# A change to a kernel

A Trainium2 kernel in Tile. Each change is traced through the code before it is run; then its result is given, and at the end why.

## The inputs

From the reference program:

~~~python
D_MODEL = 1024
BATCH = 1
SEQ = 512
DEPTH = 2
DEC_BATCH = 1
DEC_SEQ = 32
PAST_LEN = 128
CHUNK = 64
N_MIXERS = 2
N_CONV = (DEPTH + 1) // 2
N_ATTN = DEPTH // 2
N_HEADS = 8
HEAD_DIM = 64
V_DIM = 2 * HEAD_DIM
D_FF = 2816
CONV_WIDTH = 31
CONV_STATE = CONV_WIDTH - 1
Q_BLOCK = 128
EPS = 1e-6
FFN_RES = 0.5
kernel_name = "streaming_conformer_diffattn_hybrid"
_first_inputs = setup_inputs
~~~

The reference program's inputs, by name, type and shape:

~~~text
x_prompt: float32 [1, 512, 1024]
x_sample: float32 [1, 32, 1024]
cache_k: float32 [1, 1, 128, 16, 64]
cache_v: float32 [1, 1, 128, 8, 128]
state_conv: float32 [1, 1, 30, 1024]
ffn1_norm: float32 [2, 1024]
ffn1_w_gate: float32 [2, 1024, 2816]
ffn1_w_up: float32 [2, 1024, 2816]
ffn1_w_down: float32 [2, 2816, 1024]
mix_norm: float32 [2, 1024]
ffn2_norm: float32 [2, 1024]
ffn2_w_gate: float32 [2, 1024, 2816]
ffn2_w_up: float32 [2, 1024, 2816]
ffn2_w_down: float32 [2, 2816, 1024]
conv_w_pw1: float32 [1, 1024, 2048]
conv_b_pw1: float32 [1, 2048]
conv_w_dw: float32 [1, 31, 1024]
conv_b_dw: float32 [1, 1024]
conv_ln_g: float32 [1, 1024]
conv_ln_b: float32 [1, 1024]
conv_w_pw2: float32 [1, 1024, 1024]
conv_b_pw2: float32 [1, 1024]
attn_w_qkv: float32 [1, 1024, 3072]
attn_lambda_q1: float32 [1, 64]
attn_lambda_k1: float32 [1, 64]
attn_lambda_q2: float32 [1, 64]
attn_lambda_k2: float32 [1, 64]
attn_subln: float32 [1, 128]
attn_w_o: float32 [1, 1024, 1024]
final_norm: float32 [1024]
~~~

## The kernel

This version passes the check below. Parts that the changes do not touch are left out, as marked.

~~~python
import math
from contextlib import ExitStack
import concourse.bass as bass
import concourse.tile as tile
from concourse import mybir
from concourse._compat import with_exitstack
from concourse.masks import make_identity
F32 = mybir.dt.float32
F32R = mybir.dt.float32r
AF = mybir.ActivationFunctionType
ALU = mybir.AluOpType
AX = mybir.AxisListType
P = 128
NPR = 512
NSM = 32
T = NPR + NSM
HT = T // 2
DM = 1024
KD = DM // P
DFF = 2816
KF = DFF // P
NH = 8
PAST = 128
CW = 31
ST = CW - 1
UE = ST + NPR + ST + NSM
# ... lines 27 to 35 stand in the diff
V_FIN = 48
V_BPW1 = 56
V_BDW = 72
V_LNG = 80
# ... lines 40 to 47 left out
SCHED = {
    0: dict(s=((4.5, 6.5, 9), (5.5, 8.5, 16), (9.5, 15.5, 19), (20, 20, 27)), vt=13.5, pv=31,
            sm=(5.5, 11.5, 9.5, 15), n=((17.5, 22, 32.5), (34, 35.5, 46.5)), f=(3, 0, 1.5), w=(3, 0, 2.5)),
    1: dict(s=((6.5, 6.5, 10.5), (7, 9.5, 12), (9.5, 13, 19.5), (17, 23, 25)), vt=11.5, pv=31,
            sm=(7, 10.5, 14, 17), n=((19, 21, 30), (31, 38, 45)), f=(0, 1.5, 1.5), w=(0.5, 1, 4)),
    2: dict(s=((7, 7.5, 10), (8, 11.5, 14), (13, 13.5, 17), (12.5, 15.5, 17.5)), vt=9.5, pv=19.5,
# ... lines 54 to 65 left out
D_T = (0, 1, 2, 3)
P_T = (4, 5, 6, 7)
# ... lines 68 to 71 left out
def trunk_kernel(ctx, tc, xT, ckT, cv, stT, stP, wtp, vec, gu0, dn0, pw1, pw2, gu1, dn1,
                 gu2, dn2, qkv, wo, gu3, dn3, yT, kT, vT, cpT, csT):
    nc = tc.nc
    const = ctx.enter_context(tc.tile_pool(name="const", bufs=1))
    xp = ctx.enter_context(tc.tile_pool(name="xp", bufs=1))
    wraw = ctx.enter_context(tc.tile_pool(name="wraw", bufs=3))
    wsp = ctx.enter_context(tc.tile_pool(name="wsp", bufs=3))
    tp = ctx.enter_context(tc.tile_pool(name="tp", bufs=2))
    dr = ctx.enter_context(tc.tile_pool(name="dr", bufs=2, space=bass.MemoryType.DRAM))
    def f32(t):
        return t.bitcast(F32)
# ... lines 83 to 86 left out
    ones_d = const.tile([P, P], F32, name="ones_d")
# ... lines 88 to 97 left out
    lexp = const.tile([P, 2], F32, name="lexp")
    ngain = const.tile([P, V_FIN], F32, name="ngain")
    x = [xp.tile([P, T], F32, name=f"x{k}") for k in range(KD)]
    def vcol(c):
# ... lines 102 to 112 stand in the diff
        c = {"ring": ring, "ap": ap, "n": n, "uses": uses}
        rings[ring].append(c)
        return c
    def whole(c):
        items.append((len(units), None, 2))
        units.append({"chunk": c, "left": 2})
        return len(units) - 1
    def pair(pieces):
        for i in range(len(pieces)):
# ... lines 122 to 194 stand in the diff
        units[u].setdefault("pos", start)
# ... lines 196 to 208 stand in the diff
            nc.gpsimd.dma_start(out=c["t"].rearrange("p (a c) -> p a c", a=2), in_=c["add"], accum_op=ALU.add)
    def used(c):
        c["uses"] -= 1
        if c["uses"] == 0:
            load(c["ring"])
    def open_unit(u):
        hi = wsp.tile([P, WMAX], F32R, tag="whi", name="whi")
        lo = wsp.tile([P, WMAX], F32R, tag="wlo", name="wlo")
        units[u]["t"] = (hi, lo)
    def w_hi():
# ... lines 219 to 237 stand in the diff
    def at_unit():
        return items[pos["item"]][0] if pos["item"] < len(items) else len(units)
    def w_ahead(i):
        w_lo()
        while at_unit() <= min(i, len(units) - 1):
            w_split()
    def w_get(look=LOOK):
        i = pos["get"]
        pos["get"] += 1
# ... lines 247 to 275 stand in the diff
        wh, wl = hi[:, a:a + P], lo[:, a:a + P]
        for s in range(2):
            nc.tensor.matmul(out=ps[:, s, :HT], lhsT=wh, rhs=xh[:, s * HT:(s + 1) * HT],
                             start=first, stop=False)
        for s in range(2):
            nc.tensor.matmul(out=ps[:, s, :HT], lhsT=wh, rhs=xl[:, s * HT:(s + 1) * HT],
                             start=False, stop=False)
        for s in range(2):
            nc.tensor.matmul(out=ps[:, s, :HT], lhsT=wl, rhs=xh[:, s * HT:(s + 1) * HT],
                             start=False, stop=last)
    def pv(ps):
        return ps[:, :, :HT]
    xh, xl = {}, {}
    nst = {}
    def norm_tile(k, gc, split=True, sq=True):
        if split:
            h = xp.tile([P, T], F32R, tag=f"xh{k}", name=f"xh{k}")
            l = xp.tile([P, T], F32R, tag=f"xl{k}", name=f"xl{k}")
            nc.scalar.activation(out=h, in_=x[k], func=AF.Copy, scale=vcol(gc + k))
            nc.vector.scalar_tensor_tensor(out=l, in0=x[k], scalar=vcol(gc + k), in1=f32(h),
                                           op0=ALU.mult, op1=ALU.subtract)
            xh[k], xl[k] = h, l
        if sq:
            norm_sq(k)
    def norm_sq(k):
        if k == 0:
            nst["acc"] = tp.tile([P, T], F32, tag="acc", name="acc", bufs=1)
            nc.scalar.activation(out=nst["acc"], in_=x[k], func=AF.Square)
        else:
            sq = tp.tile([P, T], F32, tag="sq", name="sq", bufs=1)
            nc.scalar.activation(out=sq, in_=x[k], func=AF.Square)
            nc.vector.tensor_tensor(out=nst["acc"], in0=nst["acc"], in1=sq, op=ALU.add)
    xth, xtl = {}, {}
    def quarters(k, gc):
        h = xp.tile([P, T], F32R, tag=f"xh{k}", name=f"xh{k}")
        l = xp.tile([P, T], F32R, tag=f"xl{k}", name=f"xl{k}")
        g = vcol(gc + k)
        if k >= KD // 2:
            nc.scalar.activation(out=h, in_=x[k], func=AF.Copy, scale=g)
            nc.vector.scalar_tensor_tensor(out=l, in0=x[k], scalar=g, in1=f32(h), op0=ALU.mult, op1=ALU.subtract)
        else:
            d = tp.tile([P, T], F32, tag="u", name="xd")
            nc.vector.tensor_tensor(out=d[:, :HT], in0=x[k][:, :HT], in1=x[k][:, HT:], op=ALU.subtract)
            for c, src in ((slice(0, HT), x[k][:, :HT]), (slice(HT, T), d[:, :HT])):
                nc.scalar.activation(out=h[:, c], in_=src, func=AF.Copy, scale=g)
                nc.vector.scalar_tensor_tensor(out=l[:, c], in0=src, scalar=g, in1=f32(h[:, c]),
                                               op0=ALU.mult, op1=ALU.subtract)
        xh[k], xl[k] = h, l
# ... lines 324 to 330 stand in the diff
        nc.vector.scalar_tensor_tensor(out=t[:, 0:HT], in0=x[k][:, HT:], scalar=ng, in1=b[:, HT:],
                                       op0=ALU.mult, op1=ALU.add)
        nc.vector.scalar_tensor_tensor(out=t[:, HT:2 * HT], in0=x[k][:, :HT], scalar=ng, in1=t[:, 0:HT],
                                       op0=ALU.mult, op1=ALU.subtract)
        nc.vector.scalar_tensor_tensor(out=t[:, 2 * HT:], in0=t[:, HT:2 * HT], scalar=-1.0, in1=b[:, :HT],
                                       op0=ALU.mult, op1=ALU.subtract)
        h = hp.tile([P, 3 * HT], F32R, tag=f"xth{k}", name=f"xth{k}", bufs=1)
        l = hp.tile([P, 3 * HT], F32R, tag=f"xtl{k}", name=f"xtl{k}", bufs=1)
        nc.scalar.activation(out=h, in_=t, func=AF.Copy)
        nc.vector.tensor_tensor(out=l, in0=t, in1=f32(h), op=ALU.subtract)
        xth[k], xtl[k] = h, l
    QT = T // 4
    def quarter_sum(ps, lhs, src, first=True, last=True):
        for g in range(4):
            nc.tensor.matmul(out=ps[32 * g:32 * g + 32, 0:QT], lhsT=lhs[:, 0:32], rhs=src[:, g * QT:(g + 1) * QT],
                             start=first, stop=last)
    def quarter_bcast(ps, src):
        for g in range(4):
            nc.tensor.matmul(out=ps[:, g // 2, (g % 2) * QT:(g % 2 + 1) * QT], lhsT=selq[:, g, :], rhs=src,
                             start=True, stop=True)
    def keep_warm(ps, n):
        for _ in range(n):
            nc.tensor.matmul(out=ps[:, 0, 0:P], lhsT=ones_d, rhs=ones_m, start=True, stop=True)
    def quarter_rsqrt(dst, src, table):
        nc.scalar.activation(out=dst, in_=src, func=AF.Sqrt, bias=eps_t)
        if table is not None:
            nc.scalar.preload_act_table(table)
        nc.vector.reciprocal(out=dst, in_=dst)
    def norm_a(ps, srcs, table):
        for i, src in enumerate(srcs):
            quarter_sum(ps, ones_d, src, i == 0, i == len(srcs) - 1)
        nst["r4"] = tp.tile([P, QT], F32, tag="r4", name="r4", bufs=1)
        quarter_rsqrt(nst["r4"], ps[:, 0:QT], table)
# ... lines 364 to 367 left out
    def norm_c():
        nst["r"] = tp.tile([P, T], F32, tag="r", name="r", bufs=1)
        spread(nst["r"], nst["r4"])
    def norm_b(ps):
        quarter_bcast(ps, nst["r4"])
        nst["r"] = tp.tile([P, T], F32, tag="r", name="r", bufs=1)
        nc.scalar.activation(out=halves(nst["r"]), in_=pv(ps), func=AF.Copy)
    def split(src, h, l):
        nc.scalar.activation(out=h, in_=src, func=AF.Copy)
        nc.vector.tensor_tensor(out=l, in0=src, in1=f32(h), op=ALU.subtract)
# ... lines 378 to 380 left out
    def proj(ps, w, ks=range(KD)):
        cur[0] = w
        for k in ks:
            mm3(ps, w, k, xh[k], xl[k], k == 0, k == KD - 1)
    OPERAND = {"P1": (0, 0), "P5": (0, 1), "P2": (4, 0), "P3": (4, 1), "P7": ("t", 0), "P6": ("t", 1), "P4": ("t", 2)}
    def operand(kind, k):
        base, n = OPERAND[kind]
        h, l = (xth[k], xtl[k]) if base == "t" else (xh[base + k], xl[base + k])
        return h[:, n * HT:(n + 1) * HT], l[:, n * HT:(n + 1) * HT]
    def product(out, w, off, kind, first, last, ks):
        hi, lo = w
        for i, k in enumerate(ks):
            a = off + i * P
            bh, bl = operand(kind, k)
# ... lines 395 to 532 stand in the diff
            conv_body(alloc, next_gc, cp, dp)
    def conv_body(alloc, next_gc, cp, dp):
        NO = UE - ST
        WTB = 5
# ... lines 537 to 551 left out
        def pop(n):
            for _ in range(min(n, len(taps))):
                taps.pop(0)()
        def queue_taps(j):
            e = u_t[j]
            acc = []
# ... lines 558 to 682 left out
        def sums(j, first=False, last=False):
# ... lines 684 to 695 left out
        D, PT = D_T, P_T
# ... lines 697 to 740 left out
        sums(PT[3], last=True)
# ... lines 742 to 748 left out
        pr, pn = alloc(), alloc()
        keep_warm(pn, NFILL[1])
        for dst, src, p in ((rs, rs4, pr), (nb, nb4, pn)):
# ... lines 752 to 764 left out
        base = pos["get"]
# ... lines 766 to 804 left out
    def attn(mm, at, done):
        with tc.tile_pool(name="ap", bufs=1) as ap:
            attn_body(mm, at, done, ap)
    def attn_body(mm, at, done, ap):
        sc = 0.125
        st = {}
        oh, ol = {}, {}
        ev, late = [], []
        now = [0, 0, 0]
# ... lines 814 to 835 left out
        def rnorm():
            nst["r"] = tp.tile([P, T], F32, tag="r", name="r", bufs=1)
# ... lines 838 to 859 left out
        def fin_k(h):
# ... lines 861 to 866 left out
            ks = A("ks", [P, NSM], F32, 2)
# ... lines 868 to 887 left out
        def small(tag):
            return tp.tile([P, 2], F32, tag=tag, name=tag, bufs=3)
# ... lines 890 to 924 left out
        def atr(h, i):
# ... lines 926 to 933 left out
            src = p[:, :n * P].rearrange("q (b n) -> q b n", n=P)
# ... lines 935 to 937 left out
        def pvs(h):
# ... lines 939 to 942 left out
            for kb in range(4):
                q = slice(kb * P, NPR)
                ks = slice(kb * P, (kb + 1) * P)
# ... lines 946 to 994 left out
                nc.vector.tensor_copy(out=d["of"][:, NPR:T], in_=p[:, a * NSM:(a + 1) * NSM])
        def hn_s(h):
            d = st[h]
            d["sq"] = tp.tile([P, T], F32, tag="acc", name="sqo", bufs=1)
# ... lines 999 to 1062 left out
        def step():
# ... lines 1064 to 1082 left out
        for kr in (range(NH - 2), range(NH - 2, NH - 1), range(NH - 1, NH)):
            if kr[0] == NH - 1:
                run_due(10 ** 6)
            for o in range(2):
                for k in kr:
                    while k not in oh:
                        step()
                    need(("o", k))
                    mm3(ps2[o], w2[o], k, oh[k], ol[k], k == 0, k == NH - 1)
                    step()
        for o in range(KD):
            if o < 2:
                ps = ps2[o]
            else:
                ps = mm()
                w = w_get()
                for k in range(NH):
# ... lines 1100 to 1106 stand in the diff
            if o == 0:
                nc.scalar.preload_act_table(AF.Sqrt)
                nst["acc"] = tp.tile([P, T], F32, tag="acc", name="acc", bufs=1)
                nc.scalar.activation(out=nst["acc"], in_=x[o], func=AF.Square)
            else:
                sq = tp.tile([P, T], F32, tag="sq", name="sq", bufs=1)
# ... lines 1113 to 1134 stand in the diff
                t = yp.tile([P, T], F32, name=f"y{k}")
                q = nc.sync if k % 2 else nc.scalar
                for c in (range(2) if k == 0 else (None,)):
                    if c is None:
                        nc.vector.tensor_tensor(out=halves(t), in0=pv(pb), in1=halves(x[k]), op=ALU.mult)
                        q.dma_start(out=yT[:, k, :], in_=t)
                    else:
                        cs = slice(c * HT, (c + 1) * HT)
                        nc.vector.tensor_tensor(out=t[:, cs], in0=pb[:, c, :HT], in1=x[k][:, cs], op=ALU.mult)
                        (nc.sync, nc.scalar)[c].dma_start(out=yT[:, k, cs], in_=t[:, cs])
    with tc.manual_schedule():
        nc.scalar.preload_act_table(AF.Sqrt)
        def prologue():
            gates = rings["wr"][:2]
            for c in gates:
# ... lines 1150 to 1156 stand in the diff
                    nc.sync.dma_start(out=c["t"][:, a * P:b * P], in_=c["ap"][:, a * P:b * P])
            pieces = ((0, 1), (1, 2), (2, 4), (4, 8))
            for k in range(KD):
                nc.sync.dma_start(out=x[k], in_=xT[:, k, :])
                for a, b in pieces:
                    if a == k:
                        part(a, b)
# ... lines 1164 to 1175 stand in the diff
            nc.vector.memset(one_1, 1.0)
            nc.vector.memset(eps_t, EPS)
            nc.vector.memset(ones_m, 1.0 / P)
            nc.gpsimd.memset(selq, 0.0)
# ... lines 1180 to 1184 left out
                    p0 = 64 * a + 32 * c
                    nc.vector.tensor_copy(out=sel[p0:p0 + 32, 32 * a:32 * a + 32], in_=ident[p0:p0 + 32, p0:p0 + 32])
            nc.vector.tensor_scalar(out=ngain, in0=vecs[:, :V_FIN], scalar1=-1.0, scalar2=None, op0=ALU.mult)
            for k in range(KD):
# ... lines 1189 to 1202 stand in the diff
            nc.vector.tensor_tensor(out=lprod[:, 1:2], in0=vecs[0:64, V_LAM + 2:V_LAM + 3],
                                    in1=vecs[0:64, V_LAM + 3:V_LAM + 4], op=ALU.mult)
            nc.vector.tensor_scalar(out=subc, in0=vcol(V_SUB), scalar1=1.0 - LI, scalar2=None, op0=ALU.mult)
        def psum(n, shape, pool, tag, bufs):
# ... lines 1207 to 1230 stand in the diff
    a = w.reshape(k // P, P, m // P, P).transpose(2, 1, 0, 3).reshape(m // P, P, (k // P) * P)
    return a if order is None else a[np.asarray(order)]
def kernel(**inputs):
    import numpy as np
    import concourse.bacc as bacc
    from concourse.bass_utils import run_bass_kernel_spmd
    I = {n: np.asarray(v) for n, v in inputs.items()}
    def cols(v):
# ... lines 1239 to 1246 left out
    stp = np.concatenate([np.zeros((2, DM), np.float32), I["state_conv"][0, 0]], axis=0)
    stp = stp.reshape(8, 4, KD, P).transpose(3, 2, 1, 0)
    wd = I["conv_w_dw"][0].reshape(CW, KD, 4, 32)
# ... lines 1250 to 1265 left out
    pair = [i for j in range(KD) for i in (j + KD, j)]
# ... lines 1267 to 1271 left out
    pw2 = np.concatenate([w2[:, :512].reshape(4, 2, P, 512).transpose(0, 2, 1, 3).reshape(4, P, DM),
# ... lines 1273 to 1290 left out
    aps = {n: nc.dram_tensor(n, v.shape, mybir.dt.from_np(v.dtype), kind="ExternalInput").ap() for n, v in arr.items()}
    aps.update({n: nc.dram_tensor(n, s, F32, kind="ExternalOutput").ap() for n, s in outs.items()})
# ... lines 1293 to 1303 left out
~~~

## The check

Each version is built for the chip and then run in the instruction-level simulator with its race detector on. The run must end, and the outputs must be finite and agree with the reference within bounds. A version can fail by a data race, a semaphore race, a deadlock, NaN or inf, wrong values, a read of memory that it has not written, or a refusal by the build. The simulator fills memory that was never written with NaN and refuses most reads of bytes that still belong to an earlier tile. Tile gives a tile its slot at its first write; tiles of one tag take their slots in the order in which the code first writes them, while other ready work may be reordered; a deadlock over slots is found when the kernel is built.

## Change 1, to the kernel above

~~~diff
--- before.py
+++ after.py
@@ -27,9 +27,10 @@
 EPS = 1e-6
 LI = 0.8 - 0.6 * math.exp(-0.3)
 BIG = -float(2.0 ** 100)
-FCH = (8, 7, 7)
+FCH = (4, 4, 4, 4, 3, 3)
 QC = 512
 AHEAD = 4
+DLAG = 4
 V_F1 = 0
 V_MIX = 16
 V_F2 = 32
@@ -102,11 +103,13 @@
         return vecs[:, c:c + 1]
     WMAX = 1024
     RAWB, LOOK = 3, 2
-    rings = {"wr": [], "wu": [], "ws": []}
-    nload = {"wr": 0, "wu": 0, "ws": 0}
-    last_wu = [0]
+    rings = {"wr": [], "wd": [], "ws": []}
+    nload = {"wr": 0, "wd": 0, "ws": 0}
+    DEPTH = {"wd": 5, "ws": 3}
+    limit = {"wd": 0, "ws": 0}
     units, items = [], []
     pend_w = []
+    sums = {}
     pos = {"item": 0, "get": 0}
     ffn_pool = [None]
     def chunk(ring, ap, n, uses):
@@ -122,73 +125,86 @@
             items.append((len(units), i, 1))
         units.append({"pieces": pieces, "left": len(pieces)})
         return len(units) - 1
-    def plan_ffn(g, d):
-        jobs, m0 = [], 0
-        for n in FCH:
-            end = m0 + n
-            gate, up, both, dn = {}, {}, {}, []
-            for m in range(m0, end):
-                gate[m] = chunk("wr", g[2 * m], DM, 3 if m < m0 + 2 else 4)
-                up[m] = chunk("wu", g[2 * m + 1][:, QC:], QC, 1)
-                both[m] = chunk("ws", g[2 * m + 1], DM, 3)
-                both[m]["add"] = g[2 * m:2 * m + 2, :, :QC].rearrange("a p c -> p a c")
-            for o in range(KD):
-                dn.append(chunk("wr", d[o, :, m0 * P:end * P], n * P, 1 if o > 2 else 2))
-            a, b = m0, m0 + 1
-            order = [("P1", a), ("P1", b), ("P2", a), ("P2", b), ("P5", a), ("P5", b), ("P6", a), ("P7", a), ("P6", b),
-                     ("P4", a), ("P7", b), ("P3", a), ("P1", a + 2), ("P4", b), ("P2", a + 2), ("P3", b)]
-            for m in range(a + 2, end):
+    def layer_order(f, down):
+        order, m0 = [], 0
+        for c, n in enumerate(FCH):
+            a, b, end = m0, m0 + 1, m0 + n
+            if c == 0:
+                head = ("P1", "P5", "P2") if f else ("P1", "P2", "P5")
+                seq = [(kind, i) for kind in head + ("P6", "P7", "P4") for i in (a, b)]
+                seq += [("P3", a), ("P1", a + 2), ("P3", b), ("P2", a + 2)]
+                m = a + 2
+            else:
+                seq = [("P1", a), ("P2", a)]
+                m = a
+            for m in range(m, end):
                 more = m + 1 < end
-                order += [("P6", m), ("P5", m), ("P7", m), ("P1", m + 1) if more else ("D0", 0), ("P4", m),
-                          ("P2", m + 1) if more else ("D0", 1), ("P3", m)]
-            order += [("D0", 2), ("D1", 0), ("D1", 1), ("D1", 2)]
-            for o in range(3, KD):
-                order += [("D0", o), ("D1", o)]
-            ua, ub = whole(gate[a]), whole(gate[b])
-            wait = []
-            def flush():
-                if wait:
-                    u = pair([p for p, _ in wait])
-                    for h, (_, i) in enumerate(wait):
-                        jobs[i].update(unit=u, half=h)
-                    wait.clear()
-            for kind, i in order:
-                j = {"kind": kind, "i": i, "m0": m0, "n": n, "last": end == KF, "first": m0 == 0}
-                jobs.append(j)
-                if kind in ("D0", "D1"):
-                    j["ks"] = range(4) if kind == "D0" else range(4, n)
-                else:
-                    j["ks"] = range(4)
-                if kind in ("P1", "P2") and i in (a, b):
-                    j.update(unit=ua if i == a else ub, half=int(kind == "P2"))
-                elif kind in ("D0", "D1") and i > 2:
-                    if kind == "D0":
-                        flush()
-                        u = whole(dn[i])
-                    j.update(unit=u, half=int(kind == "D1"))
-                else:
-                    h = {"P1": 0, "P2": 1, "P4": 0, "P7": 0, "P5": 1, "D0": 0, "D1": 1}.get(kind)
-                    c = {"P1": gate, "P2": gate, "P4": up, "P5": both, "P7": both}.get(kind, {}).get(i)
-                    if kind in ("D0", "D1"):
-                        c = dn[i]
-                    cols = len(j["ks"]) * P
-                    wait.append(({"chunk": c, "half": h, "cols": cols, "sum": None if c else (kind, i)}, len(jobs) - 1))
-                    if len(wait) == 2:
-                        flush()
-                j["chunks"] = (gate.get(i), both.get(i))
-            flush()
+                seq += [("P6", m), ("P5", m), ("P7", m)] + [("P1", m + 1)] * more + [("P4", m)] + \
+                    [("P2", m + 1)] * more + [("P3", m)]
+            seq = [(kind, f, i, c) for kind, i in seq]
+            if c == 0 and f:
+                order += down[:4]
+                for i, s in enumerate(seq):
+                    order.append(s)
+                    if i < 4:
+                        order.append(down[4 + i])
+            elif c == 0:
+                order += seq
+            else:
+                step, nd = (len(seq) - DLAG) / (KD if end < KF else KD - 2), 0
+                for i, s in enumerate(seq):
+                    order.append(s)
+                    while nd < (KD if end < KF else KD - 2) and i + 1 >= DLAG + step * nd:
+                        order.append(down[nd])
+                        nd += 1
+                order += down[nd:]
+            down = [("D", f, o, c) for o in range(KD)]
             m0 = end
-        return jobs
+        return order, down
+    def plan_ffns(which):
+        order, down = [], []
+        for f in range(len(which)):
+            part, down = layer_order(f, down)
+            order += part
+        order += down
+        gate, up, both, jobs = {}, {}, {}, []
+        for kind, f, i, c in order:
+            g, d = which[f]
+            m0, n = sum(FCH[:c]), FCH[c]
+            j = {"kind": kind, "f": f, "i": i, "c": c, "m0": m0, "n": n, "cols": QC, "half": 0}
+            if kind == "D":
+                j["cols"] = n * P
+                src = chunk("wd", d[i, :, m0 * P:(m0 + n) * P], n * P, 1)
+            else:
+                if kind == "P1":
+                    gate[f, i] = chunk("wr", g[2 * i], DM, 4)
+                    both[f, i] = chunk("ws", g[2 * i + 1], DM, 3)
+                    both[f, i]["add"] = g[2 * i:2 * i + 2, :, :QC].rearrange("a p c -> p a c")
+                elif kind == "P4":
+                    up[f, i] = chunk("wd", g[2 * i + 1][:, QC:], QC, 1)
+                src = {"P1": gate, "P2": gate, "P4": up, "P5": both, "P7": both}.get(kind, {}).get((f, i))
+                j["half"] = int(kind in ("P2", "P5"))
+            j["src"] = src
+            jobs.append(j)
+        first = len(units)
+        for n in range(0, len(jobs), 2):
+            two = jobs[n:n + 2]
+            for h, j in enumerate(two):
+                j.update(unit=len(units), h=h)
+            pair([{"chunk": j["src"], "half": j["half"], "cols": j["cols"],
+                   "sum": (j["kind"], j["f"], j["i"])} for j in two])
+        return {"jobs": jobs, "gate": gate, "both": both, "unit": first, "end": len(units),
+                "limit": {r: len(rings[r]) for r in limit}}
     def add_rows(ap):
         for m in range(ap.shape[0]):
             whole(chunk("wr", ap[m], ap.shape[2], 1))
-    plans = []
-    for g, d, mid in ((gu0, dn0, (pw1, pw2)), (gu1, dn1, ()), (gu2, dn2, (qkv, wo)), (gu3, dn3, ())):
-        first = len(units)
-        jobs = plan_ffn(g, d)
-        plans.append({"jobs": jobs, "unit": first, "end": len(units)})
-        for w in mid:
-            add_rows(w)
+    plans = [plan_ffns([(gu0, dn0)])]
+    for w in (pw1, pw2):
+        add_rows(w)
+    plans.append(plan_ffns([(gu1, dn1), (gu2, dn2)]))
+    for w in (qkv, wo):
+        add_rows(w)
+    plans.append(plan_ffns([(gu3, dn3)]))
     start = 0
     for n, (u, h, k) in enumerate(items):
         items[n] = (u, h, start)
@@ -196,13 +212,13 @@
         start += k
     def load(ring):
         i = nload[ring]
-        if i >= (len(rings[ring]) if ring == "wr" else last_wu[0]):
+        if i >= (len(rings[ring]) if ring == "wr" else limit[ring]):
             return
         c = rings[ring][i]
         if ring == "wr":
             c["t"] = wraw.tile([P, WMAX], F32, tag="wr", name="wr")
         else:
-            c["t"] = ffn_pool[0].tile([P, c["n"]], F32, tag=ring, name=ring, bufs=3)
+            c["t"] = ffn_pool[0].tile([P, WMAX if ring == "ws" else QC], F32, tag=ring, name=ring, bufs=DEPTH[ring])
         nload[ring] += 1
         nc.sync.dma_start(out=c["t"][:, :c["n"]], in_=c["ap"])
         if ring == "ws":
@@ -219,19 +235,27 @@
         w_lo()
         if pos["item"] >= len(items):
             return
-        u = items[pos["item"]][0]
-        c = units[u]["chunk"]
-        open_unit(u)
-        n = c["n"]
-        nc.scalar.activation(out=units[u]["t"][0][:, :n], in_=c["t"][:, :n], func=AF.Copy)
-        pend_w.append((c, units[u]["t"]))
+        u, h, _ = items[pos["item"]]
+        if not h:
+            open_unit(u)
+        if h is None:
+            c = units[u]["chunk"]
+            n = c["n"]
+            src, (hi, lo) = c["t"][:, :n], (t[:, :n] for t in units[u]["t"])
+        else:
+            p = units[u]["pieces"][h]
+            n, c = p["cols"], p["chunk"]
+            src = sums.pop(p["sum"]) if c is None else c["t"][:, p["half"] * QC:p["half"] * QC + n]
+            hi, lo = (t[:, h * QC:h * QC + n] for t in units[u]["t"])
+        nc.scalar.activation(out=hi, in_=src, func=AF.Copy)
+        pend_w.append((c, src, hi, lo))
         pos["item"] += 1
     def w_lo():
         if pend_w:
-            c, (hi, lo) = pend_w.pop()
-            n = c["n"]
-            nc.vector.tensor_tensor(out=lo[:, :n], in0=c["t"][:, :n], in1=f32(hi[:, :n]), op=ALU.subtract)
-            used(c)
+            c, src, hi, lo = pend_w.pop()
+            nc.vector.tensor_tensor(out=lo, in0=src, in1=f32(hi), op=ALU.subtract)
+            if c is not None:
+                used(c)
     def w_split():
         w_hi()
         w_lo()
@@ -247,29 +271,13 @@
         w_ahead(i + look)
         units[i]["left"] = 0
         return units[i]["t"]
-    def prep_piece(sums):
-        u, h, _ = items[pos["item"]]
-        if h is None:
-            w_split()
-            return
-        if h == 0:
-            open_unit(u)
-        p = units[u]["pieces"][h]
-        n, c = p["cols"], p["chunk"]
-        src = sums[p["sum"]] if c is None else c["t"][:, p["half"] * QC:p["half"] * QC + n]
-        hi, lo = (t[:, h * QC:h * QC + n] for t in units[u]["t"])
-        nc.scalar.activation(out=hi, in_=src, func=AF.Copy)
-        nc.vector.tensor_tensor(out=lo, in0=src, in1=f32(hi), op=ALU.subtract)
-        if c is not None:
-            used(c)
-        pos["item"] += 1
-    def prep_to(limit, sums):
+    def prep_to(at_most):
         w_lo()
         while pos["item"] < len(items):
             u, h, at = items[pos["item"]]
-            if at > limit or h in (None, 0) and u >= 3 and units[u - 3]["left"]:
+            if h is None or at > at_most or h == 0 and u >= 3 and units[u - 3]["left"]:
                 break
-            prep_piece(sums)
+            w_split()
     def mm3(ps, w, c, xh, xl, first, last):
         hi, lo = w
         a = c * P
@@ -324,7 +332,7 @@
     def quarter_sums(k, gc):
         hp = ffn_pool[0]
         k4 = k + KD // 2
-        b = hp.tile([P, T], F32, tag="xg", name="xg", bufs=1)
+        b = tp.tile([P, T], F32, tag="g", name="xg")
         nc.scalar.activation(out=b, in_=x[k4], func=AF.Copy, scale=vcol(gc + k4))
         t = hp.tile([P, 3 * HT], F32, tag="xt", name="xt", bufs=1)
         ng = ngain[:, gc + k:gc + k + 1]
@@ -395,138 +403,140 @@
             for z, (wt, b) in enumerate(((hi, bh), (hi, bl), (lo, bh))):
                 nc.tensor.matmul(out=out, lhsT=wt[:, a:a + P], rhs=b, start=first and k == 0 and z == 0,
                                  stop=last and k == 3 and z == 2, skip_group_check=True)
-    def ffns(alloc, which, prologue=None):
-        with tc.tile_pool(name="hp", bufs=1) as hp:
+    def ffns(plan, which, prologue=None):
+        with tc.tile_pool(name="hp", bufs=1) as hp, \
+             tc.tile_pool(name="pf", bufs=1, space=bass.MemoryType.PSUM) as pf:
             ffn_pool[0] = hp
-            last_wu[0] = nload["wu"] + KF * len(which)
+            limit.update(plan["limit"])
             if prologue is None:
-                for _ in range(3):
-                    load("ws")
-                    load("wu")
+                for ring, n in DEPTH.items():
+                    for _ in range(n):
+                        load(ring)
             else:
                 prologue()
-            sched, tail = {}, []
-            sums = {}
-            jobs = []
-            for p, gc, done, last in which:
-                jobs += [dict(j, gc=gc, done=done, end=last, ready=n > 0) for n, j in enumerate(p["jobs"])]
-            n0 = 0
-            for w, (p, *_) in enumerate(which):
-                one_ffn(alloc, hp, jobs[n0:n0 + len(p["jobs"])], units[p["unit"]]["pos"], sums, sched, n0,
-                        w == 0)
-                n0 += len(p["jobs"])
-                pos["get"] = p["end"]
-            for j in sorted(sched):
-                for f in sched[j]:
-                    f()
-    def one_ffn(alloc, hp, jobs, base, sums, sched, n0, entry):
-        at = {(j["kind"], j["i"]): n0 + n for n, j in enumerate(jobs) if j["kind"][0] == "P"}
-        hh, hl = {}, {}
+            ffn_body(hp, pf, plan, which)
+            pos["get"] = plan["end"]
+    def ffn_body(hp, pf, plan, which):
+        jobs = plan["jobs"]
+        base = units[plan["unit"]]["pos"]
+        at = {(j["kind"], j["f"], j["i"], j["c"]): n for n, j in enumerate(jobs)}
+        hid = {}
         st = {}
-        def task(n, f):
-            sched.setdefault(n, []).append(f)
-        def part(tag, m):
-            return hp.tile([P, HT], F32, tag=tag, name=tag, bufs=2)
-        def copy_out(tag, m):
-            t = st[tag, m] = part(tag, m)
-            nc.scalar.activation(out=t, in_=st["q", m][:, 0, :HT], func=AF.Copy)
-        def gate_a(m):
-            st["g", m] = tp.tile([P, T], F32, tag="g", name="g")
-            nc.vector.tensor_tensor(out=st["g", m][:, :HT], in0=st["y", m], in1=st.pop(("e1", m)), op=ALU.add)
-        def up_b(m):
-            st["u", m] = tp.tile([P, T], F32, tag="u", name="u")
-            nc.vector.tensor_tensor(out=st["u", m][:, HT:], in0=st["q", m][:, 1, :HT], in1=st.pop(("e3", m)), op=ALU.add)
-        def up_a(m):
-            nc.scalar.activation(out=st["u", m][:, :HT], in_=st["q", m][:, 0, :HT], func=AF.Copy)
-        def up_r(m):
-            u = st["u", m]
-            nc.vector.tensor_tensor(out=u, in0=u, in1=nst["r"], op=ALU.mult)
-        def gate_b(m):
-            g = st["g", m]
-            nc.vector.tensor_tensor(out=g[:, HT:], in0=st["q", m][:, 1, :HT], in1=st.pop(("e2", m)), op=ALU.add)
-            nc.vector.tensor_tensor(out=g, in0=g, in1=nst["r"], op=ALU.mult)
-            nc.scalar.activation(out=g, in_=g, func=AF.Silu)
-        def hidden(m, k):
-            g = st["g", m]
-            nc.vector.scalar_tensor_tensor(out=g, in0=g, scalar=-1.0, in1=st.pop(("u", m)), op0=ALU.mult, op1=ALU.mult)
-            hh[k] = hp.tile([P, T], F32R, tag=f"hh{k}", name=f"hh{k}")
-            nc.scalar.activation(out=hh[k], in_=g, func=AF.Copy)
-        def hidden_lo(m, k):
-            hl[k] = hp.tile([P, T], F32R, tag=f"hl{k}", name=f"hl{k}")
-            nc.vector.tensor_tensor(out=hl[k], in0=st.pop(("g", m)), in1=f32(hh[k]), op=ALU.subtract)
-        def sum_tile(kind, m):
-            t = sums[kind, m] = hp.tile([P, QC], F32, tag=f"s{kind}", name=f"s{kind}", bufs=2)
-            return t
-        def add(kind, m, a, b, release):
-            nc.vector.tensor_tensor(out=sum_tile(kind, m), in0=a(), in1=b(), op=ALU.add)
-            for c in release:
-                used(c)
-        for (kind, m), n in at.items():
-            if kind != "P1":
-                continue
-            j = next(x for x in jobs if x["kind"] == "P1" and x["i"] == m)
-            gate, up = j["chunks"]
-            a = {k: at[k, m] for k in ("P1", "P2", "P3", "P4", "P5", "P6", "P7")}
-            def lo(c):
-                return lambda: c["t"][:, :QC]
-            def hi(c):
-                return lambda: c["t"][:, QC:]
-            def s(kind, m=m):
-                return lambda: sums[kind, m]
-            for t, kind, x0, x1, rel in ((a["P6"] - AHEAD, "P6", hi(up), lo(gate), (up, gate)),
-                                         (a["P7"] - AHEAD + 1, "P3", s("P6"), hi(gate), (gate,))):
-                task(max(t, n0), lambda kind=kind, m=m, x0=x0, x1=x1, rel=rel: add(kind, m, x0, x1, rel))
-            k = m - j["m0"]
-            for t, fn in ((a["P1"] + 1, lambda m=m: copy_out("e1", m)), (a["P2"] + 1, lambda m=m: gate_a(m)),
-                          (a["P6"] + 1, lambda m=m: copy_out("e2", m)), (a["P7"] + 1, lambda m=m: copy_out("e3", m)),
-                          (max(a["P7"], a["P5"]) + 2, lambda m=m: up_b(m)), (a["P4"] + 1, lambda m=m: up_a(m)),
-                          (a["P4"] + 2, lambda m=m: up_r(m)), (a["P3"] + 1, lambda m=m: gate_b(m)),
-                          (a["P3"] + 2, lambda m=m, k=k: hidden(m, k)), (a["P3"] + (3 if k + 1 < j["n"] else 2), lambda m=m, k=k: hidden_lo(m, k))):
-                task(t, fn)
-        if entry:
-            for k in range(KD // 2):
-                task(n0 + k, lambda k=k: quarter_sums(k, jobs[0]["gc"]))
-        def evict(o, job):
-            ps = st.pop(("d", o))
-            if job["last"] and job["end"] is not None and o == KD - 1:
-                job["end"](o, ps)
+        sched = {}
+        def task(n, f, late=False):
+            sched.setdefault(max(n, 0), ([], []))[late].append(f)
+        def ptile(tag):
+            if tag == "y":
+                return pf.tile([P, 512], F32, tag="py", name="py", bufs=2)
+            return pf.tile([P, 2, 512], F32, tag="p" + tag, name="p" + tag, bufs=2 if tag == "q" else 1)
+        def block(f, m, c, k):
+            a = {kind: at[kind, f, m, c] for kind in ("P1", "P2", "P3", "P4", "P5", "P6", "P7")}
+            gate, both = plan["gate"][f, m], plan["both"][f, m]
+            b = {}
+            def part(n):
+                b[n] = hp.tile([P, HT], F32, tag="e", name="e", bufs=4)
+                nc.scalar.activation(out=b[n], in_=st["q", f, m][:, 0, :HT], func=AF.Copy)
+            def gate_a():
+                b["g"] = tp.tile([P, T], F32, tag="g", name="g")
+                nc.vector.tensor_tensor(out=b["g"][:, :HT], in0=st["y", f, m][:, :HT], in1=b["e1"], op=ALU.add)
+            def up_b():
+                b["u"] = tp.tile([P, T], F32, tag="u", name="u")
+                nc.vector.tensor_tensor(out=b["u"][:, HT:], in0=st["q", f, m][:, 1, :HT], in1=b["e3"], op=ALU.add)
+            def up_a():
+                nc.scalar.activation(out=b["u"][:, :HT], in_=st["q", f, m][:, 0, :HT], func=AF.Copy)
+            def up_r():
+                nc.vector.tensor_tensor(out=b["u"], in0=b["u"], in1=nst["r"], op=ALU.mult)
+            def gate_b():
+                g = b["g"]
+                nc.vector.tensor_tensor(out=g[:, HT:], in0=st["q", f, m][:, 1, :HT], in1=b["e2"], op=ALU.add)
+                nc.vector.tensor_tensor(out=g, in0=g, in1=nst["r"], op=ALU.mult)
+            def silu():
+                nc.scalar.activation(out=b["g"], in_=b["g"], func=AF.Silu)
+            def prod():
+                nc.vector.scalar_tensor_tensor(out=b["g"], in0=b["g"], scalar=-1.0, in1=b["u"],
+                                               op0=ALU.mult, op1=ALU.mult)
+            def hidden():
+                t = f"{4 * (c % 2) + k}"
+                b["h"], b["l"] = (hp.tile([P, T], F32R, tag=z + t, name=z + t) for z in ("hh", "hl"))
+                nc.scalar.activation(out=b["h"], in_=b["g"], func=AF.Copy)
+            def hidden_lo():
+                nc.vector.tensor_tensor(out=b["l"], in0=b["g"], in1=f32(b["h"]), op=ALU.subtract)
+                hid[f, m] = b["h"], b["l"]
+            def total(kind, x0, x1, c1, c0=None):
+                t = sums[kind, f, m] = hp.tile([P, QC], F32, tag="s", name="s", bufs=3)
+                nc.vector.tensor_tensor(out=t, in0=x0, in1=x1, op=ALU.add)
+                b[kind] = t
+                for x_ in (c0, c1):
+                    if x_ is not None:
+                        used(x_)
+            task(a["P6"] - AHEAD, lambda: total("P6", both["t"][:, QC:], gate["t"][:, :QC], gate, both))
+            task(a["P3"] - AHEAD - 1, lambda: total("P3", b["P6"], gate["t"][:, QC:], gate))
+            task(a["P1"] + 1, lambda: part("e1"))
+            task(max(a["P2"], a["P1"] + 1) + 1, gate_a)
+            task(a["P6"] + 1, lambda: part("e2"))
+            task(a["P7"] + 1, lambda: part("e3"))
+            task(max(a["P7"], a["P5"]) + 2, up_b)
+            task(a["P4"] + 1, up_a)
+            task(a["P4"] + 2, up_r, True)
+            task(a["P3"] + 1, gate_b)
+            for z, fn in enumerate((silu, prod, hidden, hidden_lo)):
+                task(a["P3"] + (2 + z if m < KF - 1 else 1 + z // 2), fn, True)
+        def evict(j):
+            o, (gc, done, end) = j["i"], which[j["f"]]
+            ps = st.pop(("d", j["f"], o, j["c"]))
+            last = j["c"] == len(FCH) - 1
+            if last and end is not None and o == KD - 1:
+                end(o, ps, ptile("y"))
                 return
             nc.vector.scalar_tensor_tensor(out=halves(x[o]), in0=pv(ps), scalar=0.5, in1=halves(x[o]),
                                            op0=ALU.mult, op1=ALU.add)
-            if job["last"]:
-                job["done"](o)
-        for n, job in enumerate(jobs):
-            n += n0
-            prep_now(n, n0, base, sums, sched)
-            kind, i = job["kind"], job["i"]
-            u = units[job["unit"]]
-            w, off = u["t"], job["half"] * QC
-            if n == n0 + 4:
-                norm_a(alloc()[:, 0, :], [nst["acc"]], AF.Silu)
-                norm_c()
-            if kind in ("D0", "D1"):
-                if kind == "D0":
-                    st["d", i] = alloc()
-                hi, lo = w
-                for c, k in enumerate(job["ks"]):
-                    mm3(st["d", i], (hi[:, off:], lo[:, off:]), c, hh[k], hl[k], k == 0, k == job["n"] - 1)
-                if kind == "D1":
-                    task(n + 1, lambda i=i, job=job: evict(i, job))
+            if last:
+                done(o)
+        def norm():
+            norm_a(ptile("y"), [nst["acc"]], AF.Silu)
+            norm_c()
+        for f in range(len(which)):
+            for c, n in enumerate(FCH):
+                for k in range(n):
+                    block(f, sum(FCH[:c]) + k, c, k)
+            if f:
+                task(at["D", f - 1, KD - 1, len(FCH) - 1] + 3, norm)
+        for n, j in enumerate(jobs):
+            if j["kind"] == "D":
+                task(n + 1, lambda j=j: evict(j))
+        for k in range(KD // 2):
+            task(k, lambda k=k: quarter_sums(k, which[0][0]))
+        task(4, norm)
+        for n, j in enumerate(jobs):
+            now, late = sched.pop(n, ((), ()))
+            for fn in now:
+                fn()
+            prep_to(base + n + AHEAD)
+            for fn in late:
+                fn()
+            kind, f, i = j["kind"], j["f"], j["i"]
+            u = units[j["unit"]]
+            hi, lo = u["t"]
+            off = j["h"] * QC
+            if kind == "D":
+                ps = st["d", f, i, j["c"]] = ptile("d")
+                for k in range(j["n"]):
+                    hh, hl = hid[f, j["m0"] + k]
+                    mm3(ps, (hi[:, off:], lo[:, off:]), k, hh, hl, k == 0, k == j["n"] - 1)
             else:
                 if kind == "P1":
-                    st["q", i] = alloc()
+                    st["q", f, i] = ptile("q")
+                elif kind == "P2":
+                    st["y", f, i] = ptile("y")
                 if kind == "P2":
-                    if (i - job["m0"]) % 2 == 0:
-                        st["yy"] = alloc()
-                    st["y", i] = st["yy"][:, (i - job["m0"]) % 2, :HT]
-                q = st["q", i]
-                out = {"P2": st.get(("y", i)), "P5": q[:, 1, :HT], "P3": q[:, 1, :HT]}.get(kind, q[:, 0, :HT])
-                product(out, w, off, kind, kind in ("P1", "P2", "P5"), kind in ("P4", "P2", "P3"), job["ks"])
+                    out = st["y", f, i][:, :HT]
+                else:
+                    out = st["q", f, i][:, int(kind in ("P5", "P3")), :HT]
+                product(out, u["t"], off, kind, kind in ("P1", "P2", "P5"), kind in ("P4", "P2", "P3"), range(4))
             u["left"] -= 1
-    def prep_now(n, n0, base, sums, sched):
-        for f in sched.pop(n, ()):
-            f()
-        prep_to(base + n - n0 + AHEAD, sums)
+        for n in sorted(sched):
+            for fn in sched[n][0] + sched[n][1]:
+                fn()
     def conv(alloc, next_gc):
         with tc.tile_pool(name="cp", bufs=1) as cp, \
              tc.tile_pool(name="dp", bufs=1, space=bass.MemoryType.DRAM) as dp:
@@ -1100,7 +1110,7 @@
                     mm3(ps, w, k, oh[k], ol[k], k == 0, k == NH - 1)
             nc.vector.tensor_tensor(out=halves(x[o]), in0=pv(ps), in1=halves(x[o]), op=ALU.add)
             done(o)
-    def final(al):
+    def final():
         def gain(o):
             nc.scalar.activation(out=x[o], in_=x[o], func=AF.Copy, scale=vcol(V_FIN + o))
         def done(o):
@@ -1113,22 +1123,22 @@
                 nc.scalar.activation(out=sq, in_=x[o], func=AF.Square)
                 nc.vector.tensor_tensor(out=nst["acc"], in0=nst["acc"], in1=sq, op=ALU.add)
             gain(o)
-        def last(o, ps):
-            pn = al()
-            quarter_sum(pn[:, 0, :], ones_d, nst["acc"], True, False)
+        def last(o, ps, pn):
+            quarter_sum(pn, ones_d, nst["acc"], True, False)
             sq = tp.tile([P, T], F32, tag="sq", name="sq", bufs=1)
             for c in range(2):
                 cs = slice(c * HT, (c + 1) * HT)
                 nc.vector.scalar_tensor_tensor(out=x[o][:, cs], in0=ps[:, c, :HT], scalar=0.5, in1=x[o][:, cs],
                                                op0=ALU.mult, op1=ALU.add)
                 nc.scalar.activation(out=sq[:, cs], in_=x[o][:, cs], func=AF.Square)
-            quarter_sum(pn[:, 0, :], ones_d, sq, False, True)
+            quarter_sum(pn, ones_d, sq, False, True)
             nst["r4"] = tp.tile([P, QT], F32, tag="r4", name="r4", bufs=1)
-            quarter_rsqrt(nst["r4"], pn[:, 0, 0:QT], None)
+            quarter_rsqrt(nst["r4"], pn[:, 0:QT], None)
             gain(o)
-        ffns(al, [(plans[3], V_F2 + KD, done, last)])
-        with tc.tile_pool(name="yp", bufs=1) as yp:
-            pb = al()
+        ffns(plans[2], [(V_F2 + KD, done, last)])
+        with tc.tile_pool(name="yp", bufs=1) as yp, \
+             tc.tile_pool(name="psc", bufs=1, space=bass.MemoryType.PSUM) as pp:
+            pb = pp.tile([P, 2, 512], F32, name="pb")
             keep_warm(pb, NFIN)
             quarter_bcast(pb, nst["r4"])
             for k in range(KD):
@@ -1150,7 +1160,8 @@
                 c["t"] = wraw.tile([P, WMAX], F32, tag="wr", name="wr")
             for u in range(2):
                 open_unit(u)
-            pos["item"] = nload["wr"] = 2
+            pos["item"] = 4
+            nload["wr"] = 2
             nc.sync.dma_start(out=vecs[:, :V_HEAD], in_=vec[:, :V_HEAD])
             def part(a, b):
                 for c in gates:
@@ -1164,12 +1175,13 @@
                 if k == 5:
                     load("ws")
             load("ws")
-            load("wu")
-            load("wu")
+            load("wd")
+            load("wd")
             nc.sync.dma_start(out=vecs[:, V_HEAD:], in_=vec[:, V_HEAD:])
             load("wr")
             load("ws")
-            load("wu")
+            for _ in range(3):
+                load("wd")
             make_identity(nc, ident)
             nc.vector.memset(ones_d, 1.0 / DM)
             nc.vector.memset(ones_e, 1.0 / P)
@@ -1189,14 +1201,17 @@
                 quarters(k, V_F1)
                 for a, b in pieces:
                     if a == k:
-                        c = slice(a * P, b * P)
-                        for u in range(2):
-                            nc.scalar.activation(out=units[u]["t"][0][:, c], in_=gates[u]["t"][:, c], func=AF.Copy)
-                        for u in range(2):
-                            nc.vector.tensor_tensor(out=units[u]["t"][1][:, c], in0=gates[u]["t"][:, c],
-                                                    in1=f32(units[u]["t"][0][:, c]), op=ALU.subtract)
+                        hi, lo = units[a // 4]["t"]
+                        for z in range(2):
+                            c = slice(a % 4 * P + z * QC, (a % 4 + b - a) * P + z * QC)
+                            nc.scalar.activation(out=hi[:, c], in_=gates[z]["t"][:, a * P:b * P], func=AF.Copy)
+                        for z in range(2):
+                            c = slice(a % 4 * P + z * QC, (a % 4 + b - a) * P + z * QC)
+                            nc.vector.tensor_tensor(out=lo[:, c], in0=gates[z]["t"][:, a * P:b * P],
+                                                    in1=f32(hi[:, c]), op=ALU.subtract)
                 norm_sq(k)
             for c in gates:
+                used(c)
                 used(c)
             nc.vector.tensor_tensor(out=lprod[:, 0:1], in0=vecs[0:64, V_LAM:V_LAM + 1],
                                     in1=vecs[0:64, V_LAM + 1:V_LAM + 2], op=ALU.mult)
@@ -1207,24 +1222,21 @@
             def f():
                 return pool.tile(shape, F32, tag=tag, name=tag, bufs=bufs)
             return f
+        def between(o):
+            quarters(o, V_F1 + KD)
+            norm_sq(o)
+            if o >= KD // 2:
+                quarter_sums(o - KD // 2, V_F1 + KD)
+        ffns(plans[0], [(V_F1, lambda o: norm_tile(o, V_MIX), None)], prologue)
         with tc.tile_pool(name="psa", bufs=4, space=bass.MemoryType.PSUM) as pp:
-            al = psum(4, [P, 2, 512], pp, "a", 4)
-            def between(o):
-                quarters(o, V_F1 + KD)
-                norm_sq(o)
-                if o >= KD // 2:
-                    quarter_sums(o - KD // 2, V_F1 + KD)
-            ffns(al, [(plans[0], V_F1, lambda o: norm_tile(o, V_MIX), None)], prologue)
-            conv(al, V_F2)
-            ffns(al, [(plans[1], V_F2, between, None), (plans[2], V_F1 + KD, lambda o: norm_tile(o, V_MIX + KD), None)])
+            conv(psum(4, [P, 2, 512], pp, "a", 4), V_F2)
+        ffns(plans[1], [(V_F2, between, None), (V_F1 + KD, lambda o: norm_tile(o, V_MIX + KD), None)])
         def into_ffn(o):
             quarters(o, V_F2 + KD)
             norm_sq(o)
         with tc.tile_pool(name="psb", bufs=2, space=bass.MemoryType.PSUM) as pp:
             attn(psum(2, [P, 2, 512], pp, "m", 2), psum(4, [P, 512], pp, "t", 4), into_ffn)
-        with tc.tile_pool(name="psc", bufs=4, space=bass.MemoryType.PSUM) as pp:
-            al = psum(4, [P, 2, 512], pp, "c", 4)
-            final(al)
+        final()
 def _stripes(w, order=None):
     import numpy as np
     k, m = w.shape
~~~

### Trace

**1. The diff, hunk by hunk.**
- Constants: `FCH = (4, 4, 4, 4, 3, 3)`, new `DLAG = 4`.
- Rings: "wu" becomes "wd" (5 deep), which also carries down chunks; "ws" stays 3 deep. `limit` replaces `last_wu`; `sums` moves out to the kernel body.
- Planning: `layer_order` and `plan_ffns` interleave down jobs with the next chunk; every unit is a pair of pieces.
- `load`, `w_hi`, `w_lo`, `prep_to`: pieces and whole units share one path.
- `quarter_sums`: `b` moves from its own tag "xg" to `tp` tag "g".
- `ffn_body`: new PSUM pool "pf" (py, pq, pd), tags "e" (4), "s" (3), hh/hl with `4 * (c % 2) + k`; tasks split into now and late.
- `final`, prologue and top level: PSUM scopes and the gate split change.

**2. Sizes and banks.** The sum 4+4+4+4+3+3 is 22 = KF. PSUM: py takes 2 banks, pq 2×2, pd 2, which is 8 of 8. The conv, attention and "psc" pools are no longer open at the same time as "pf". In `hp`, "xg" goes, "e" is 4 tiles in place of 6 and "s" 3 in place of 4, while "wd" grows by two 2 KiB tiles; on balance the pool shrinks. Space is not the issue.

**3. Prologue split.** Are units 0 and 1 filled as the jobs read them? Jobs 0..3 are P1a, P1b, P2a, P2b, so unit 0 holds columns 0..511 of both gates and unit 1 columns 512..1023. `hi, lo = units[a // 4]["t"]` with offset `z*QC` gives just that; piece (4, 8) fills all of unit 1. Two `used(c)` calls per gate stand for P1 and P2, leaving two for the sums. `pos["item"] = 4` agrees. Loads come to 3 on "ws" and 5 on "wd".

**4. Job numbers, first layer, chunk 0.** P1a 0, P1b 1, P2a 2, P2b 3, P5a 4, P5b 5, P6a 6, P6b 7, P7a 8, P7b 9, P4a 10, P4b 11, P3a 12, P1c 13, P3b 14, P2c 15, P6c 16, P5c 17, P7c 18, P1d 19, P4c 20, P2d 21, P3c 22, P6d 23, P5d 24, P7d 25, P4d 26, P3d 27. Chunk 1 begins at 28.

**5. Weight pieces.** Does a sum exist when its piece is split? Total P6a runs at 2, and item 6 is split at 2 by `prep_to(base + n + AHEAD)`, which follows the now tasks. Total P3a runs at 7, item 12 is split at 8. Tag "s": the fourth tile, P3b at 9, needs P6a, whose last reader is total P3a at 7. P6c at 12 comes after P6b's last read at 9. `open_unit` for jobs n+4 and n+5 needs unit u−3, jobs n−2 and n−1, already issued. These orders hold.

**6. PSUM groups.** q has 2 slots: P1c at 13 needs qa, and `gate_b` for a is a now task at 13, ahead of the job. e2a is copied at 7 before P7a at 8; e3a at 9 before P4a at 10. For block d, `up_b` runs at 27 before P3d is issued at 27. py: `gate_a` for a runs at 3 and the norm takes its tile at 4. pd has one slot, and evict at n+1 precedes any next D. Nothing is overwritten here.

**7. Hidden tiles against the downs.** The last P3 of chunk 0 is 27; `hidden_lo` is late at 32. The first D follows four chunk-1 jobs, so it is job 32, and late tasks precede the job. For the last block `1 + z // 2` puts `hidden_lo` at P3+2, and two leftover downs put the first D of that chunk at P3+3. `hid` is therefore filled in time. Tags of chunk c+2 come after all downs of chunk c.

**8. Layer seam.** Four downs, then P1a at offset 4: evict of down 3 runs at 4 as a now task, so xh[0..3] are new. P2a at offset 12 follows evict of down 7, also at 12. The norm lies at 14, before the first `up_r`. Operands are in order.

**9. Tags "e", "u" and "g".** "e": e3a at 9 takes e1a's place, freed at 3; e1c at 14 has e2a or e3a. "u": `up_b` for c at 20 needs ua, last read by `prod` at 15. Both are fine.

For "g" the pool is `tp`, bufs=2, and no `bufs` is given in `b["g"] = tp.tile([P, T], F32, tag="g", name="g")`. The xg tiles at 0..3 are read out inside their own call. g of a is first written at 3, g of b at 4. The third, g of c, is written by `gate_a` at `max(a["P2"], a["P1"] + 1) + 1` = max(15, 14)+1 = 16, a now task. When is g of a last read? P3a is 12, and `task(a["P3"] + (2 + z if m < KF - 1 else 1 + z // 2), fn, True)` gives silu 14, prod 15, hidden 16 late, `hidden_lo` 17 late. g of b ends at 14+5 = 19.

So at 16 both slots are live, and the write of g of c stands in the code before the `hidden_lo` that frees g of a.

**10. Does anything break that wait?** `gate_a` and `hidden_lo` are both `nc.vector.tensor_tensor`. The PSUM page of the Trainium skill calls VectorE's queue strict FIFO, so once issued in that order, `hidden_lo` cannot overtake. The old spacing had P3a at 11, `hidden_lo` at 14 and the third `gate_a` at 15, so two slots sufficed; the new stretch of silu, prod, hidden and `hidden_lo` over four jobs crosses it by one. A scheduler free to reorder could lift `hidden_lo` of a, which does not depend on g of c. Yet the body lies under `with tc.manual_schedule():`, whose name indicates that code order is kept; the Trainium skill does not say.

**11. Does it recur?** Steady blocks: g of d is written at 22, and g of b is free after 19. Block e at 30 needs g of c, done at 27. In the second layer of a plan P3a is 20, P2c is 23 relative to its start, so `gate_a` is at 24 against `hidden_lo` at 25: the same crossing.

**12. Other places.** Lookahead from conv and attention reaches only the first two units of the next plan; these are P1 and P2 pieces on "wr", already loaded by `used`. `last` gets its py tile while "pf" is open. Neither fails.

**13. Weighing.** One fault stands: the third "g" tile waits on a slot freed only by a later Vector instruction. With code order kept it is certain and found at build, before values exist. Doubt remains over whether the builder moves `hidden_lo` ahead. The forecast is a deadlock over the slots of tag "g".

Verdict before the run: it deadlocks (chance of passing: 27 in 100).

### Result

The version deadlocked.

~~~text
DeadlockException: Deadlock detected!
Tile wd_623 (needed by I-624, InstDMACopy from kernel.py::223) is waiting for a slot of tag 'wd' (without tag= or offset=, a tile's tag is its name) of pool 'hp' (bufs=5); all of that tag's slots are held by wd_143, wd_145, wd_147, wd_428, wd_450.
Tile g_617 (needed by I-618, InstTensorTensor from kernel.py::441) is waiting for a slot of tag 'g' (without tag= or offset=, a tile's tag is its name) of pool 'tp' (bufs=2); all of that tag's slots are held by g_344, g_373.
If the tiles on a line above must be live at the same time, raise bufs= for their tag or give some of them another tag.
  line 1305, in kernel: with tile.TileContext(nc) as tc:
~~~

## Trying a fix

Step 9 found it: g_617 is the third block's `gate_a` tile at 16; g_344 and g_373 are the first two blocks', the former held until `hidden_lo` at 17. wd_623 is likely only a consequence: its refill waits on a Vector split behind g_617.

~~~diff
--- before.py
+++ after.py
@@ -481,5 +481,5 @@
             task(a["P3"] + 1, gate_b)
             for z, fn in enumerate((silu, prod, hidden, hidden_lo)):
-                task(a["P3"] + (2 + z if m < KF - 1 else 1 + z // 2), fn, True)
+                task(a["P3"] + (2 if m < KF - 1 else 1) + z // 2, fn, True)
         def evict(j):
             o, (gc, done, end) = j["i"], which[j["f"]]
~~~

With two tasks per job, `hidden_lo` of the first block is late at 15, before `gate_a` at 16; at the layer seam it is 23 against 24. No tile or byte is added. `up_r` still precedes `prod`, hidden tags of two chunks back are already read, and the downs still find `hid` filled. The main risk is a fault that the deadlock hid, such as pool space in left-out parts or another ring. Chance of passing: 79 in 100.

The patched version passed the check.

The pass confirms that spacing for tag "g" was the fault, and the 'wd' line went with it. The patch cures it by moving `hidden_lo` two jobs earlier, except in the last block. It gives up part of the change's staggering: `silu` and `prod` now share a job, as do `hidden` and `hidden_lo`. The margin is one job, 15 against 16 and 23 against 24. The patched version was not run on a chip.

## Why change 1 failed

Rule, from the check and the message: a tile gets its slot at its first write. If every slot of its tag is then held, and only later instructions on the same engine in the order kept would free one, the build deadlocks.

The passing kernel kept to it by one job: its `silu` ran inside `gate_b` and its product inside `hidden`, so `hidden_lo` of the first block came at 14 and the third `gate_a` at 15.

On a chip. The build stops while the instructions are being ordered, so no program exists and nothing reaches a chip.

The trace in hindsight. Step 9 decided it, and its jobs, tasks and slots hold when recounted. Step 10 leaned on a guess, that `with tc.manual_schedule():` keeps code order; the deadlock supports it, since `hidden_lo` was not moved ahead. The trace did not foresee the 'wd' line, which went away with no edit to that ring and so was secondary. Step 11's second crossing, 24 against 25, was never reached by the failing build; in the patched version `hidden_lo` stands at 23 there. Step 12's lookahead leans partly on left-out lines.

To carry over. When a change lengthens or shifts a software pipeline in a hand-ordered schedule, list for each tag the job of every first write and of the last use of each tile that may still hold a slot, and within one job note which task comes first. Where all the slots are held and the holders' last uses are on the engine that makes the write, the last use of at least one holder must come before the write in code order; it need not be the tile `bufs` places earlier.
